# A change to a kernel

A Trainium2 kernel in raw Bass. Each change is traced through the code before it is run; then its result is given, and at the end why.

## The inputs

From the reference program:

~~~python
D_MODEL = 1024
BATCH = 1
SEQ = 256
DEPTH = 2
GRID_W = 64
CTX_LEN = 256
N_MIXERS = 3
D_FF = 2816
N_MOD = 9
EPS = 1e-6
SSD_D_INNER = 2 * D_MODEL
SSD_HEAD_DIM = 64
SSD_N_HEADS = SSD_D_INNER // SSD_HEAD_DIM
SSD_N_GROUPS = 4
SSD_D_STATE = 128
SSD_CONV_W = 5
SSD_CHUNK = 128
SSD_GN = SSD_N_GROUPS * SSD_D_STATE
SSD_CONV_DIM = SSD_D_INNER + 2 * SSD_GN
SSD_IN_DIM = SSD_D_INNER + SSD_CONV_DIM + 2 * SSD_N_HEADS
POOL_WINDOWS = (2, 4, 8, 16)
POOL_GROUPS = 4
POOL_GROUP_DIM = D_MODEL // POOL_GROUPS
HY_ORDER = 2
HY_SHORT_W = 3
HY_EMB_DIM = 33
HY_BANDS = (HY_EMB_DIM - 1) // 2
HY_FILTER_HIDDEN = 64
HY_MAX_DECAY = math.log(1e-2) / 0.3
HY_MIN_DECAY = math.log(1e-2) / 1.5
MIX_WIDTH = 2 * D_MODEL
HEAD_DIM = 128
HGRN_WIDTH = MIX_WIDTH // 2
NSA_WIDTH = MIX_WIDTH - HGRN_WIDTH
HGRN_HEADS = HGRN_WIDTH // HEAD_DIM
NSA_HEADS = NSA_WIDTH // HEAD_DIM
NSA_KV_GROUPS = 2
NSA_HEADS_PER_GROUP = NSA_HEADS // NSA_KV_GROUPS
KV_WIDTH = NSA_KV_GROUPS * HEAD_DIM
def setup_inputs(seed=0):
    out = dict(first_inputs(seed))
    for name, value in second_inputs(seed + 1).items():
        if name != "x":
            out[name + "_2"] = value
    return out
def setup_inputs(seed=0):
    import zlib
    import numpy as np
    out = dict(_drawn_inputs(seed))
    spreads = {}
    factors = {'pool_b': 3.416, 'cmp_pos_k_2': 8.0, 'cmp_b1_k_2': 64.0, 'cmp_b1_v_2': 8.0}
    for name, (base, spread) in spreads.items():
        noise = np.random.default_rng([zlib.crc32(name.encode()), seed]).standard_normal(out[name].shape)
        drawn = base * np.exp(spread * noise) if base else spread * noise
        out[name] = __import__('jax').numpy.asarray(drawn.astype(out[name].dtype))
    for name, factor in factors.items():
        out[name] = (out[name] * factor).astype(out[name].dtype)
    return out
~~~

## The kernel

This version passes the check below. Parts that the changes do not touch are left out, as marked.

~~~python
from contextlib import ExitStack
import numpy as np
import concourse.bass as bass
from concourse import mybir
F32 = mybir.dt.float32
F32R = mybir.dt.float32r
U8 = mybir.dt.uint8
ALU = mybir.AluOpType
ACT = mybir.ActivationFunctionType
AX = mybir.AxisListType
P = 128
T = 256
TT = T // P
# ... lines 14 to 36 left out
CMP_BLOCK, CMP_STRIDE = 32, 16
NCMP = (T - CMP_BLOCK) // CMP_STRIDE + 1
ROT = 32
THETA = 500000.0
SCALE = 128 ** -0.5
NEG = -1e30
# ... lines 43 to 46 left out
BOTH_PAIRS = 5 * D // 512
# ... lines 48 to 85 left out
ROW_TILES = 5
LAST_ROWS = 62
def shape_constants():
    ident = np.eye(P, dtype=np.float32)
# ... lines 90 to 97 stand in the diff
    cmp_mask = np.full((TT, P, 16), NEG, np.float32)
    cmp_mask[:, :, :NCMP] = np.where(ends[None, :] <= t[:, None], 0.0, NEG).reshape(TT, P, NCMP)
    inv = np.float32(THETA) ** (np.float32(-2.0) * np.arange(ROT // 2, dtype=np.float32) / np.float32(ROT))
    def rope(pos):
        ang = pos.astype(np.float32)[None, :] * inv[:, None]
        return np.tile(np.cos(ang), (2, 1)).astype(np.float32), np.tile(np.sin(ang), (2, 1)).astype(np.float32)
    cos_t, sin_t = rope(t)
    cos_e, sin_e = rope(ends)
    rot = np.zeros((ROT, ROT), np.float32)
    half = ROT // 2
    for i in range(half):
        rot[half + i, i] = -1.0
        rot[i, half + i] = 1.0
    wide = np.zeros((P, 2 * T + 32 + ROT), np.float32)
# ... lines 112 to 118 stand in the diff
    levels[:, len(LEVELS) - 1] = s == l
    rows = T // GRID_W
    pool = np.zeros((len(WINDOWS), T, T), np.float32)
    for g, w in enumerate(WINDOWS):
        r_of, c_of = t // GRID_W, t % GRID_W
        for o in range(T):
# ... lines 125 to 128 left out
            pool[g, inside, o] = np.float32(1.0) / np.float32((r1 - r0) * (c1 - c0))
        pool[g] -= np.eye(T, dtype=np.float32)
    return f32, levels.reshape(P, -1), pool
def two_block_kernel(nc, a, out):
    ctx = ExitStack()
    with ctx:
        base = 16512
        KIB = 1024
        top = [base]
        def fixed(name, shape, dt=F32):
            nbytes = int(np.prod(shape[1:])) * (1 if dt == U8 else 4)
# ... lines 140 to 152 left out
        NCONST = P + 2 * T + P + 32 + 2 * T + 32 + ROT
        consts = fixed("consts", [P, NCONST])
# ... lines 155 to 171 left out
        def over(name, shape, off, dt=F32):
            assert off + int(np.prod(shape[1:])) * (1 if dt == U8 else 4) <= room, (name, off, room)
            return nc.alloc_sbuf_tensor_at(name, shape, dt, offset=region + off)
# ... lines 175 to 181 left out
        both = streams[:, :, 0:2 * KB * T].rearrange("p s (h k t) -> p s h k t", h=2, k=KB)
# ... lines 183 to 198 left out
        tokc = over("tok_cols", [P, 4, TT, 64], 12 * KIB)
# ... lines 200 to 208 left out
        cpad = [over(f"conv_pad{i}", [P, 2, 2, T + 2 * PAD], 80 * KIB + 4224 * i) for i in range(2)]
        xsil = nc.alloc_sbuf_tensor_at("x_silu", [P, 2, 2, T], F32, offset=scratch_at)
        cacc = nc.alloc_sbuf_tensor_at("conv_acc", [P, 2, 2, T], F32, offset=scratch_at + 4 * KIB)
        qb = over("q_bcast", [P, EH, T], 32 * KIB)
# ... lines 213 to 221 stand in the diff
        pool_m = over("pool_m", [P, 2 * len(WINDOWS), T], 48 * KIB)
        pq = over("pool_q", [P, TT, len(WINDOWS), T], 56 * KIB)
        ps_cols = over("pool_cols", [P, 2, KB], 64 * KIB)
# ... lines 225 to 253 left out
        pt1 = over("pt_keys1", [P, H2, P], 80 * KIB)
        ptc = over("pt_cmp", [P, H2, T], 16 * KIB)
        prc = over("p_cmp", [P, TT, H2, 16], 84 * KIB)
        y_out = over("y_out", [P, KB, T], 72 * KIB)
# ... lines 258 to 264 stand in the diff
        _o += 32
        cos_t, sin_t = consts[0:ROT, _o:_o + T], consts[0:ROT, _o + T:_o + 2 * T]
        _o += 2 * T
        cos_e, sin_e = consts[0:ROT, _o:_o + 16], consts[0:ROT, _o + 16:_o + 32]
        rot = consts[0:ROT, _o + 32:_o + 32 + ROT]
        def col(name):
# ... lines 271 to 276 stand in the diff
                sem[name] = ctx.enter_context(nc.semaphore(name))
        make("consts_in", "rows_in", "x_in", "mask_in", "w2_in", "ssd_in", "pool_in", "set_up")
        landed = [ctx.enter_context(nc.semaphore(f"chunk_in{i}")) for i in range(SLOTS)]
        lo_done = [ctx.enter_context(nc.semaphore(f"lo_done{i}")) for i in range(SLOTS)]
        ada_in = [ctx.enter_context(nc.semaphore(f"ada_in{i}")) for i in range(ADA_FIRST)]
        make("hi_done", "chunk_used",
             "ada_half", "ada_done", "ada_rows", "ada_acc", "ada_turned", "mods_done", "silu_c",
             "cols_turned", "cols_done", "x_turned", "x_done",
             "squares", "stat_done", "root_done", "fold_cols", "fold_sum", "final_root", "final_recip", "final_spread", "recip_done", "rstd_spread", "scaled", "u_hi_done", "u_done",
             "silu_done", "mult_done", "h_hi_done", "h_done", "y_done",
# ... lines 287 to 293 stand in the diff
             "hgrn_step_v", "hgrn_step_a", "scan_done", "av_done", "o_kept", "o_sq", "o_stat", "o_root", "o_recip", "o_rstd",
             "o_gated", "fin_hi_done", "fin_done", "roped", "rope_done", "win_made", "win_hi_done", "win_done", "cmp_parts", "cmp_summed",
             "cmp_silu", "cmp_out", "cmp_kept", "cmp_rot", "cmp_ready", "c_score", "c_diff", "c_exp", "c_prob",
             "c_turned", "c_kept", "c_av", "score_done", "score_max", "score_exp", "prob_done", "p_turned",
# ... lines 298 to 300 left out
        S = sem
# ... lines 302 to 346 left out
        def _(sp):
# ... lines 348 to 378 left out
            for name, (t, at, n) in ROWS.items():
                sp.dma_start(rows[at:at + n, t, :], row_src[name]).then_inc(S["rows_in"], 16)
# ... lines 381 to 418 left out
        def _(pool):
# ... lines 420 to 462 left out
            for t, h0, h1, kept in ((0, 0, 3 * EH, 6), (0, 3 * EH, HEADS, 8), (1, 0, 2 * EH, 8), (1, 2 * EH, HEADS, 8)):
                pool.wait_ge(S["lat_kept"], kept)
                pool.wait_ge(S["state_done"], 2 * (3 + t))
                pool.tensor_tensor(y[:, t, HP * h0:HP * h1].rearrange("p (h q) -> p h q", q=HP),
                                   xl_tok[:, t, HP * h0:HP * h1].rearrange("p (h q) -> p h q", q=HP),
                                   dcol[:, h0:h1].unsqueeze(2).to_broadcast([P, h1 - h0, HP]), ALU.mult)\
                    .then_inc(S["skip_done"], 1)
            pool.wait_ge(S["q_stored"], 16)
            for gd in range(2 * GROUPS):
                grp, d = gd // 2, gd % 2
                for part in range(2):
                    if gd == 0:
                        pool.wait_ge(*((S["state_done"], 2 * GROUPS), (S["conv_done"], 12))[part])
                    elif gd == 1:
                        pool.wait_ge(S["off_done"], 4 * GROUPS)
                    else:
                        pool.wait_ge(S["seg_done"], 2 * (gd - 1) + part + 1)
# ... lines 480 to 490 left out
            for l in range(DEPTH):
# ... lines 492 to 494 left out
                for lev, half in enumerate(LEVELS):
# ... lines 496 to 499 left out
                    ref = hv_[:, :, 0, half - 1:half].to_broadcast([P, H2 * T // (2 * half), half])
                    pool.tensor_tensor(bv[:, :, 1, :], hv_[:, :, 1, :], ref, ALU.subtract).then_inc(S["lev_diff"], 1)
                    pool.tensor_tensor(bv[:, :, 0, :], ref, hv_[:, :, 0, :], ALU.subtract).then_inc(S["lev_diff"], 1)
                pool.wait_ge(S["av_done"], 4 * (l + 1))
                for kv in range(2):
                    pool.memset(win[kv][:, :, :, NCMP:16], 0.0).then_inc(S["win_made"], 1)
                    for half in range(2):
# ... lines 507 to 509 left out
                        pool.tensor_tensor(win[kv][:, n0:n0 + CMP_STRIDE, :, 0:NCMP], src,
                                           pos.unsqueeze(2).unsqueeze(3).to_broadcast([P, CMP_STRIDE, 2, NCMP]), ALU.add)\
                            .then_inc(S["win_made"], 1)
        @block.tensor
        def _(pe):
# ... lines 515 to 544 left out
            def ada_sums(slots, loads, bk, by_half):
                for slot in slots:
                    pe.wait_ge(ada_in[slot], 16 * loads)
                for k in range(KB):
                    for blk in range(4):
                        strip = 32 * blk
                        at = 512 * (k % 4) + P * blk
# ... lines 552 to 558 left out
            def ada_turn(pair, bk, at, buf):
                pe.wait_ge(S["ada_rows"], pair + 1)
                pe.transpose(bank[bk][:, at:at + P], ada_rows[buf][:, :], ident).then_inc(S["ada_turned"], 1)
# ... lines 562 to 582 left out
            def project(c, bk, uh, ul, u_from=None):
# ... lines 584 to 587 left out
                for blk in range(2):
                    f = slice(blk * P, (blk + 1) * P)
# ... lines 590 to 593 left out
            def project_tokens(c, bk, n, uh, ul):
                take(c)
                wh, wl = chunk(c, KB, n)
                for tile in range(TT):
                    t = slice(tile * P, (tile + 1) * P)
# ... lines 599 to 602 left out
            def ffn(i, beside=None):
# ... lines 604 to 608 left out
                def hidden(c, bk, u_from=None, j=0, between=None):
# ... lines 610 to 614 left out
                    for blk in range(2):
                        if blk and between:
                            between()
                        f = slice(blk * P, (blk + 1) * P)
# ... lines 619 to 622 left out
                def down(c, opens, closes, j=0, hh=h_hi, hl=h_lo):
                    take(c, j)
                    wh, wl = chunk(c, 2, D)
                    for b in range(KB):
                        f = slice(b * P, (b + 1) * P)
# ... lines 628 to 681 left out
            for t in range(ROW_TILES):
                n = P if t < ROW_TILES - 1 else LAST_ROWS
                dst = bank[t // 4][:, (t % 4) * P:(t % 4) * P + n]
                pe.transpose(dst, rows[0:n, t, :], ident[0:n, 0:n]).then_inc(S["cols_turned"], 1)
            pe.wait_ge(S["x_in"], 32)
            for stream in range(2):
                for pr in range(KB // 2):
                    if stream:
                        pe.wait_ge(S["x_done"], pr + 1)
                    for kk in range(2):
                        for tile in range(TT):
                            k = 2 * pr + kk
                            m = pe.transpose(bank[4 + pr][:, kk * T + tile * P:kk * T + (tile + 1) * P],
                                             x_in[stream][:, tile, k * P:(k + 1) * P], ident)
# ... lines 696 to 718 left out
            def xbc(i):
# ... lines 720 to 725 left out
                for blk in range(2):
                    f = slice(blk * P, (blk + 1) * P)
# ... lines 728 to 732 left out
            def turn(i):
# ... lines 734 to 739 left out
                for s in ((1,) if i < 2 else (0, 1)):
# ... lines 741 to 745 left out
                    for tile in range(TT):
                        for blk in range(2):
                            m = pe.transpose(bank[3 - s][:, (2 * tile + blk) * P:(2 * tile + blk + 1) * P],
                                             xsil[:, blk, s, tile * P:(tile + 1) * P], ident)
# ... lines 750 to 759 left out
            for i in range(12):
# ... lines 761 to 763 left out
                if i == 3:
                    pe.wait_ge(S["dt_cols"], 4)
                    pe.wait_ge(S["dt_exp"], 4)
                    for which, slab in enumerate((q_rows, dtt[0], dtt[5], dtt[6])):
                        for tile in range(TT):
                            at = (which * TT + tile) * 64
                            m = pe.transpose(bank[3][:, at:at + 64], slab[64:P, tile * P:(tile + 1) * P],
                                             ident[64:P, 64:P])
# ... lines 772 to 777 left out
            def z_chunk(z):
                if z >= 3:
                    pe.wait_ge(S["z_kept"], z - 2)
# ... lines 781 to 789 left out
            for tile in range(TT):
                for g in range(GROUPS):
                    for d in range(2):
                        if n >= 4:
                            pe.wait_ge(S["off_added"], n - 3)
                        pe.matmul(bank[n % 4][:, :], CT[:, g, tile * P:(tile + 1) * P], hc[:, d, g, :],
                                  start=True, stop=True).then_inc(S["off_done"], 1)
                        n += 1
            pe.wait_ge(S["off_added"], n)
# ... lines 799 to 804 stand in the diff
                m.then_inc(S["cb_done"], 1)
            b_dot_c(0)
            for gd in range(2 * GROUPS):
                g, d = gd // 2, gd % 2
# ... lines 809 to 814 left out
                for h in range(EH):
                    if h % (EH // 2) == 0:
                        pe.wait_ge(S["m_done"], 2 * gd + h // (EH // 2) + 1)
                    for key, m_, parts in ((d, e_long[d], (0, 1)), (1 - d, e_short[d], (1 - d,))):
                        for lt in parts:
                            lhs = m_[:, h, lt * P:(lt + 1) * P] if m_ is e_long[d] else m_[:, h, :]
                            m = pe.matmul(bank[DIAG_BANKS[g % 2][lt]][:, h * HP:(h + 1) * HP], lhs,
                                          xl_tok[:, key, (g * EH + h) * HP:(g * EH + h + 1) * HP],
                                          start=d == 0 and h == 0 and m_ is e_long[d], stop=d == 1,
                                          skip_group_check=True)
                m.then_inc(S["diag_done"], 1)
            pe.wait_ge(S["z_kept"], 8)
            for u in range(INNER // P // 2):
# ... lines 828 to 834 left out
                for kk in range(2):
                    for tile in range(TT):
                        k = 2 * u + kk
                        m = pe.transpose(bank[G_BANKS[u % 4]][:, kk * T + tile * P:kk * T + (tile + 1) * P],
                                         y[:, tile, k * P:(k + 1) * P], ident)
                m.then_inc(S["g_turned"], 1)
            pe.wait_ge(S["y_added"], 2 * GROUPS)
            def out_chunk(c, o, kh, bk, hi, lo):
                take(c)
                wh, wl = chunk(c, KB, 256)
                for blk in range(2):
                    f = slice(blk * P, (blk + 1) * P)
# ... lines 847 to 864 left out
            for g in range(len(WINDOWS)):
                pe.wait_ge(S["u_done"], 8 * NSP["l1_pool"] + 2 * g + 2)
                for tile in range(TT):
                    t = slice(tile * P, (tile + 1) * P)
# ... lines 869 to 884 left out
            def level(l, i):
# ... lines 886 to 899 left out
                else:
                    ka, qa = (hk, hq) if i < 0 else (((qk, scratch)[i % 2]),) * 2
                    for un in range(H2 * TT):
                        h, tile = un // TT, un % TT
                        t = slice(tile * P, (tile + 1) * P)
# ... lines 905 to 907 left out
            def score(l, br, s):
# ... lines 909 to 912 left out
                if s < 2:
                    pe.matmul(ps[:, :].rearrange("p (h s) -> p h s", h=4), ident,
                              causal.unsqueeze(1).to_broadcast([P, 4, P]), start=True, stop=False,
# ... lines 916 to 919 left out
                else:
# ... lines 921 to 924 left out
                    m = pe.matmul(ps[:, :].rearrange("p (h s) -> p h s", h=2)[:, :, P:T], ident,
                                  causal.unsqueeze(1).to_broadcast([P, 2, P]), start=False, stop=True,
                                  skip_group_check=True)
                m.then_inc(S["score_done"], 1)
            def turn_probs(l, br, n):
# ... lines 930 to 934 left out
                for hh in range(4):
                    h = 4 * half + hh
                    src = (pr0[:, h, :], pr1[:, h, 0:P], pr1[:, h, P:T])[part]
                    m = pe.transpose(bank[2 + n % 2][:, hh * P:(hh + 1) * P], src, ident)
                m.then_inc(S["p_turned"], 1)
            def weigh_values(l, br):
# ... lines 941 to 943 left out
                for hp in range(4):
                    f = slice(hp // 2 * P, (hp // 2 + 1) * P)
# ... lines 946 to 950 left out
            def compress(l, i):
# ... lines 952 to 956 left out
                for n in range(CMP_BLOCK // 2):
                    at = (i % 2) * (CMP_BLOCK // 2) + n
                    m = pe.matmul(bank[5 + kv][0:64, 0:256].rearrange("p (r n) -> p r n", r=2),
                                  win_hl[kv][:, at, :, :, :], whl[:, :, c % SLOTS, n * P:(n + 1) * P],
                                  start=at == 0, stop=at == CMP_BLOCK - 1)
                m.then_inc(S["chunk_used"], 1)
            def sum_parts(l, kv):
                pe.wait_ge(S["cmp_parts"], 2 * l + kv + 1)
                n = 0
                for r in range(2):
                    for s in range(2):
                        m = pe.matmul(bank[5 + kv][:, 256:288], cmp_parts[0:64, kv, r * P:(r + 1) * P],
                                      ident[0:64, 32 * s:32 * s + 32], start=n == 0, stop=n == 3)
# ... lines 970 to 978 left out
            for l in range(DEPTH):
                norm_by_token(f"pre{l}")
                if l == 0:
                    pe.wait_ge(S["final_recip"], 1)
                    for tile in range(TT):
                        m = pe.matmul(bank[3][:, tile * P:(tile + 1) * P],
                                      rstd[N["pre0"] % 2][:, 4 + tile:5 + tile].to_broadcast([P, P]), ident,
# ... lines 986 to 1058 left out
                for tile in range(TT):
                    pe.matmul(bank[0][:, tile * P:(tile + 1) * P].rearrange("p (h n) -> p h n", n=16), ident,
                              cmp_mask[tile].unsqueeze(1).to_broadcast([P, H2, 16]), start=True, stop=False,
# ... lines 1062 to 1073 left out
                for hp in range(4):
# ... lines 1075 to 1078 left out
                    for hh in range(2):
                        for tile in range(TT):
                            m = pe.transpose(bank[2 + hp % 2][0:16, hh * T + tile * P:hh * T + (tile + 1) * P],
                                             prc[:, tile, 2 * hp + hh, :], ident)
# ... lines 1083 to 1110 left out
            for tile in range(TT):
                for half in range(2):
                    for k in range(4):
                        m = pe.transpose(bank[4 + 2 * tile + half][:, k * P:(k + 1) * P],
                                         x[:, 4 * half + k, tile * P:(tile + 1) * P], ident)
                    m.then_inc(S["x_out_turned"], 1)
        @block.scalar
        def _(act):
            def hi(c, slot, loads, n=CH, first=False):
# ... lines 1120 to 1122 left out
                nc.scalar.activation(whi[slot][:, 0:n], raw[slot][:, 0:n], ACT.Copy).then_inc(S["hi_done"], 1)
# ... lines 1124 to 1126 left out
            def squares(name, src, ready):
                if name not in ("ctx_f0", "lat_f0", "ctx_ssd"):
                    nc.scalar.activation(root_table[:, :], zero_col[:, :], ACT.Sqrt)
                for k in range(KB):
                    act.wait_ge(S["x_done"], ready(k))
                    nc.scalar.activation(scratch[:, k, :], src[:, k, :], ACT.Square).then_inc(S["squares"], 1)
            def after(stage):
                return lambda k: XD[stage] - KB + k + 1
            def root(name, bk=3):
                n = N[name]
                act.wait_ge(S["stat_done"], n + 1)
                c = slice(0, TT if name in BY_TOKEN else T)
# ... lines 1139 to 1147 left out
            def ffn(i, beside=None):
# ... lines 1149 to 1155 left out
                def h_rounded(j, to=h_hi):
                    act.wait_ge(S["mult_done"], pairs + j)
                    nc.scalar.activation(to[:, :, :].rearrange("p k t -> p (k t)"), hf[:, :], ACT.Copy)\
# ... lines 1159 to 1177 left out
            act.dma_start(consts[:, :], a["shape_consts"]).then_inc(S["consts_in"], 16)
# ... lines 1179 to 1210 left out
            R = slice(64, P)
# ... lines 1212 to 1220 left out
            def lat_keep(xi):
                act.wait_ge(S["turned"], 3 + 2 * xi)
                nc.scalar.activation(xl_tok[:, :, 256 * xi:256 * xi + 256],
                                     bank[3][:, :].rearrange("p (t n) -> p t n", t=TT), ACT.Copy)\
                    .then_inc(S["lat_kept"], 1)
            def state_keep(g):
                for d in range(2):
                    act.wait_ge(S["state_done"], 2 * g + d + 1)
                    nc.scalar.activation(hc[:, d, g, :], bank[d][:, :], ACT.Copy).then_inc(S["state_kept"], 1)
            for i in range(12):
# ... lines 1231 to 1237 left out
                for blk in range(2):
                    nc.scalar.activation(cpad[i % 2][:, blk, 0:ns, PAD:PAD + T],
                                         bank[4 + blk + 2 * (i % 2)][:, 0:ns * T].rearrange("p (s t) -> p s t", s=ns),
                                         ACT.Copy).then_inc(S["conv_in"], 1)
# ... lines 1242 to 1262 left out
            def z_keep(z):
                act.wait_ge(S["chunk_used"], c0 + 14 + z)
                nc.scalar.activation(sz[:, :, 256 * z:256 * z + 256],
                                     bank[4 + z % 3][:, :].rearrange("p (t n) -> p t n", t=TT), ACT.Silu)\
                    .then_inc(S["z_kept"], 1)
# ... lines 1268 to 1271 left out
            def group_squares(g):
                for tile in range(TT):
                    un = 2 * g + tile
# ... lines 1275 to 1281 stand in the diff
                nc.scalar.activation(small[:, 24 + 2 * g0:24 + 2 * g1], small[:, 16 + 2 * g0:16 + 2 * g1], ACT.Sqrt,
                                     bias=EPS, scale=1.0 / 512).then_inc(S["g_root"], 1)
            def g_rounded(u):
                act.wait_ge(S["g_turned"], u + 1)
# ... lines 1286 to 1289 left out
            for gd in range(2 * GROUPS):
                g, d = gd // 2, gd % 2
                for part in range(2):
                    act.wait_ge(S["seg_done"], 2 * gd + part + 1)
                    hs_ = slice(part * EH // 2, (part + 1) * EH // 2)
                    nc.scalar.activation(e_long[d][:, hs_, :], e_long[d][:, hs_, :], ACT.Exp)
                    nc.scalar.activation(e_short[d][:, hs_, :], e_short[d][:, hs_, :], ACT.Exp)\
                        .then_inc(S["e_done"], 1)
                if d == 0:
# ... lines 1299 to 1305 stand in the diff
                if d == 0 and g >= 2:
                    group_squares(g - 2)
            group_squares(GROUPS - 2)
            group_roots(0, GROUPS - 1)
# ... lines 1310 to 1333 left out
            for g in range(len(WINDOWS)):
# ... lines 1335 to 1338 left out
                nc.scalar.activation(pq[:, :, g, :], bank[4 + g][:, :].rearrange("p (t n) -> p t n", t=TT), ACT.Copy)\
# ... lines 1340 to 1346 left out
            for l in range(DEPTH):
# ... lines 1348 to 1360 left out
                dst = ([(hk[:, 2 * i:2 * i + 2, :], ACT.Copy) for i in range(4)]
                       + [(hq[:, 2 * i:2 * i + 2, :], ACT.Copy) for i in range(4)]
                       + [(hv[:, :, 256 * i:256 * i + 256], ACT.Copy) for i in range(4)]
                       + [(kvc[:, i, :, :], ACT.Copy) for i in range(2)] + [(ksw[:, i, :, :], ACT.Copy) for i in range(2)]
                       + [(vsw[:, i, :, :], ACT.Copy) for i in range(2)]
                       + [(nq[:, 2 * i:2 * i + 2, :], ACT.Copy) for i in range(4)] + [(gates[:, :, :], ACT.Sigmoid)]
                       + [(szh[:, 2 * i:2 * i + 2, :], ACT.Silu) for i in range(4)]
                       + [(snz[:, 2 * i:2 * i + 2, :], ACT.Silu) for i in range(4)])
                for i, (into, fn) in enumerate(dst):
# ... lines 1370 to 1391 left out
                    if i == LEVEL_AT(0):
                        act.wait_ge(S["lev_done"], (NL + 1) * l + 2)
                        for b in range(2):
                            nc.scalar.activation(attn_off[:, 4 * b:4 * b + 4, :].rearrange("p h t -> p (h t)"),
                                                 bank[b][:, :], ACT.Copy).then_inc(S["off_kept"], 1)
                    if i == AV_AT:
                        for b in range(4):
                            act.wait_ge(S["av_done"], 4 * l + b + 1)
                            nc.scalar.activation(o_h[:, 2 * b:2 * b + 2, :].rearrange("p h t -> p (h t)"),
                                                 bank[b][:, :], ACT.Copy).then_inc(S["o_kept"], 1)
                            nc.scalar.activation(scratch[:, 2 * b:2 * b + 2, :].rearrange("p h t -> p (h t)"),
                                                 bank[b][:, :], ACT.Square).then_inc(S["o_sq"], 1)
# ... lines 1404 to 1407 left out
                    if i >= AV_AT + 2:
                        kv = i - AV_AT - 2
                        act.wait_ge(S["win_made"], 6 * l + 3 * kv + 3)
                        nc.scalar.activation(win_hi[kv], win[kv][:, :, :, :], ACT.Copy)\
                            .then_inc(S["win_hi_done"], 1)
                def score_exps(br, s):
# ... lines 1414 to 1419 left out
                    for hh, h in enumerate(heads):
                        at = h if s < 2 else H2 + h
                        m = nc.scalar.activation((pr0 if s < 2 else pr1)[:, h, :], bank[s % 2][:, hh * n:(hh + 1) * n],
                                                 ACT.Exp, bias=sums[:, at:at + 1], scale=SCALE,
                                                 accum_out=sums[:, 16 + at:17 + at])
                    m.then_inc(S["score_exp"], 1)
                def keep_turned(br, n):
# ... lines 1427 to 1433 left out
                    nc.scalar.activation(into, bank[2][:, :].rearrange("p (h t) -> p h t", h=4), ACT.Copy)\
                        .then_inc(S["p_kept_a"], 1)
                def parts_keep(kv):
                    act.wait_ge(S["chunk_used"], c0 + 33 + 2 * kv)
                    nc.scalar.activation(cmp_parts[0:64, kv, :], bank[5 + kv][0:64, 0:256], ACT.Copy)\
# ... lines 1439 to 1453 left out
                nc.scalar.activation(kcmp[:, :, :].rearrange("p g n -> p (g n)"), bank[7][:, 0:32], ACT.Copy)\
# ... lines 1455 to 1464 left out
                nc.scalar.activation(vcmp[0:16, :, :].rearrange("p g n -> p (g n)"), bank[5][0:16, 0:256], ACT.Copy)\
# ... lines 1466 to 1471 left out
                for hp in range(4):
                    act.wait_ge(S["c_turned"], 4 * l + hp + 1)
                    nc.scalar.activation(ptc[0:16, 2 * hp:2 * hp + 2, :].rearrange("p h t -> p (h t)"),
                                         bank[2 + hp % 2][0:16, :], ACT.Copy).then_inc(S["c_kept"], 1)
                keep_turned(0, 2)
                keep_turned(0, 4)
                for b in range(4):
                    act.wait_ge(S["o_gated"], 4 * l + b + 1)
                    nc.scalar.activation(fin_hi[:, 2 * b:2 * b + 2, :], scratch[:, 2 * b:2 * b + 2, :], ACT.Copy)\
# ... lines 1481 to 1485 left out
                for hp in range(4):
                    act.wait_ge(S["n_gated"], 4 * l + hp + 1)
                    nc.scalar.activation(fin_hi[:, H2 + 2 * hp:H2 + 2 * hp + 2, :], scratch[:, 2 * hp:2 * hp + 2, :],
                                         ACT.Copy).then_inc(S["fin_hi_done"], 1)
                for o in range(4):
                    for kh in range(2):
                        i = 35 + 2 * o + kh
                        if kh:
                            act.wait_ge(S["chunk_used"], c0 + i + 1)
                            nc.scalar.activation(y_out[:, 2 * o:2 * o + 2, :].rearrange("p k t -> p (k t)"),
                                                 bank[o % 3][:, :], ACT.Copy).then_inc(S["out_kept"], 1)
                            for blk in range(2):
                                nc.scalar.activation(scratch[:, 2 * o + blk, :], bank[o % 3][:, blk * T:(blk + 1) * T],
                                                     ACT.Square).then_inc(S["squares"], 1)
# ... lines 1500 to 1502 left out
            for n in (0, 2):
                act.wait_ge(S["x_out_turned"], n + 1)
                nc.scalar.activation(x_out[:, n // 2, 0:512], bank[4 + n][:, :], ACT.Copy).then_inc(S["x_out_kept"], 1)
        @block.vector
        def _(ve):
# ... lines 1508 to 1511 left out
            def lo(c, n=CH, j=0):
                slot = c % SLOTS
                ve.wait_ge(S["hi_done"], c + 1 + SLOTS * j)
                ve.tensor_tensor(wlo[slot][:, 0:n], raw[slot][:, 0:n], whi[slot][:, 0:n].bitcast(F32), ALU.subtract)\
# ... lines 1516 to 1530 left out
            def modulation(l, s, v):
                ve.wait_ge(S["mods_done"], ADA_CHUNKS * l + 4 * (3 * s + 2))
                at = 8 * (3 * s + 1)
# ... lines 1534 to 1560 left out
            def ada_half(pair, half):
                ve.wait_ge(ada_in[half], 16 * (pair - ADA_FIRST // 2 + 2))
                at = (pair - BOTH_PAIRS) * 6 + 3 * half
                for kk in range(4):
                    k = 4 * half + kk
                    w = ada[half][:, :, :].rearrange("p k n -> p (k n)")[:, 512 * kk:512 * kk + 512]
                    if kk:
                        ve.wait_ge(S["ada_acc"], at + kk)
# ... lines 1569 to 1581 left out
            def ffn(i, beside=None):
# ... lines 1583 to 1629 left out
                at = 8 * (6 * s + 2)
                ve.tensor_scalar(gate[:, :], mods[l][:, at:at + 8, v], 0.5, None, ALU.mult).then_inc(S["dve_step"], 1)
# ... lines 1632 to 1659 left out
            ve.tensor_tensor(mods_all[:, 0:2 * ADA_FIRST, :],
                             bank[0][:, :].rearrange("p (b v) -> p b v", v=32)[:, :, 0:2],
                             cols[:, 0:2 * ADA_FIRST].unsqueeze(2).to_broadcast([P, 2 * ADA_FIRST, 2]), ALU.add)\
# ... lines 1663 to 1666 left out
            def masks():
# ... lines 1668 to 1675 left out
                ve.tensor_tensor(e2, lg, lbc[:, 0, :].unsqueeze(1).to_broadcast([P, 2, H2]), ALU.subtract)\
                    .then_inc(S["lb_diff"], 1)
            def bounds():
# ... lines 1679 to 1683 left out
                ve.tensor_tensor(e2, e2, lbc[:, 0, :].unsqueeze(1).to_broadcast([P, 2, H2]), ALU.mult)\
# ... lines 1685 to 1688 left out
                ve.tensor_tensor(e2[:, 1, :], lbc[:, 0, :], e2[:, 0, :], ALU.subtract).then_inc(S["dve_step"], 1)
# ... lines 1690 to 1713 left out
            R, RF, RB = slice(64, P), slice(64, 96), slice(96, P)
# ... lines 1715 to 1743 left out
            for s in range(2):
                ve.tensor_tensor_scan(t3[:, s * T:(s + 1) * T], ones[R, 0:1].to_broadcast([64, T]),
# ... lines 1746 to 1755 left out
            ve.tensor_tensor(q_rows[RB, :], dtt[1][RB, 0:T], sum_b[:, 0:T], ALU.subtract).then_inc(S["dt_cols"], 2)
# ... lines 1757 to 1760 left out
            ve.tensor_tensor(dtt[4][RB, 0:T], sum_b[:, T:2 * T], dtt[1][RB, T:2 * T], ALU.subtract)\
# ... lines 1762 to 1764 left out
            def ctx_keep(i):
# ... lines 1766 to 1770 left out
                else:
# ... lines 1772 to 1776 left out
                    for d in range(2):
                        for tile in range(TT):
                            h0 = d * HEADS + 4 * xi
                            w = tokc[:, 3, tile, h0:h0 + 4].unsqueeze(2).to_broadcast([P, 4, HP])
# ... lines 1781 to 1807 left out
            for i in range(12):
# ... lines 1809 to 1812 left out
                if i == 3:
                    ve.wait_ge(S["tok_turned"], 1)
                    ve.tensor_copy(tokc[:, :, :, :].rearrange("p w t c -> p (w t c)"), bank[3][:, :])\
# ... lines 1816 to 1819 left out
            for tile in range(TT):
                for g in range(GROUPS):
                    ve.wait_ge(S["skip_done"], (1 + (g == 3), 3 + g // 2)[tile])
                    for d in range(2):
                        h0 = d * HEADS + g * EH
                        yg = y[:, tile, 512 * g:512 * g + 512]
                        ve.wait_ge(S["off_done"], n + 1)
                        ve.tensor_tensor(tmp_off[:, n % 2, :].rearrange("p (h q) -> p h q", q=HP),
                                         bank[n % 4][:, :].rearrange("p (h q) -> p h q", q=HP),
                                         tokc[:, 2, tile, h0:h0 + EH].unsqueeze(2).to_broadcast([P, EH, HP]),
                                         ALU.mult).then_inc(S["off_added"], 1)
                        n += 1
                        ve.wait_ge(S["off_added"], n)
# ... lines 1833 to 1836 left out
            def seg(gd):
# ... lines 1838 to 1840 left out
                if gd == 1:
                    ve.wait_ge(S["seg_done"], 2)
                for h in range(EH):
                    if h % (EH // 2) == 0:
                        part = h // (EH // 2)
# ... lines 1846 to 1861 stand in the diff
                    if h % (EH // 2) == 0:
# ... lines 1863 to 1871 stand in the diff
                ve.wait_ge(S["diag_done"], 2 * g + 2)
                ve.wait_ge(S["z_kept"], 2 * g + 2)
                for tile in range(TT):
                    yg = y[:, tile, 512 * g:512 * g + 512]
# ... lines 1876 to 1888 left out
            def group_norm(g0, g1):
# ... lines 1890 to 1893 left out
                for g in range(g0, g1):
                    for tile in range(TT):
                        yg = y[:, tile, 512 * g:512 * g + 512]
                        at = 16 + 2 * g + tile
                        ve.tensor_scalar(yg, yg, small[:, at:at + 1], None, ALU.mult).then_inc(S["g_norm"], 1)
            def g_rest(k):
                ve.wait_ge(S["g_hi_kept"], k // 2 * 2 + 2)
                ve.scalar_tensor_tensor(g_lo[:, k, :], bank[G_BANKS[k // 2 % 4]][:, (k % 2) * T:(k % 2 + 1) * T],
                                        col("ssd_norm")[:, k:k + 1], g_hi[:, k, :].bitcast(F32),
                                        ALU.mult, ALU.subtract).then_inc(S["g_ready"], 1)
# ... lines 1904 to 1976 left out
            def rope(t, sin, cos, ps, shape):
                tmp = rtmp[:, 0:shape[1], 0:shape[2]]
                ve.tensor_tensor(tmp, ps, sin.unsqueeze(1).to_broadcast(shape), ALU.mult).then_inc(S["dve_step"], 1)
                ve.tensor_tensor(t, t, cos.unsqueeze(1).to_broadcast(shape), ALU.mult).then_inc(S["dve_step"], 1)
# ... lines 1981 to 1983 left out
            def keep_level(l, i):
# ... lines 1985 to 1989 left out
                for b in range(4):
                    ve.copy_predicated(flat[:, 4 * b:4 * b + 4, :],
                                       level_mask[:, which, :].unsqueeze(1).to_broadcast([P, 4, P]),
                                       bank[b][:, :].rearrange("p (u q) -> p u q", u=4)).then_inc(S["lev_kept"], 1)
            for l in range(DEPTH):
# ... lines 1995 to 2005 left out
                for i in range(NP_):
# ... lines 2007 to 2019 left out
                    if i == NP_ - 1:
                        ve.wait_ge(S["proj_kept"], kept + 27)
                        for b in range(4):
                            hs2 = slice(2 * b, 2 * b + 2)
# ... lines 2024 to 2028 left out
                        for b in range(4):
                            hs2 = slice(2 * b, 2 * b + 2)
# ... lines 2031 to 2038 left out
                    if i == 5:
                        ve.wait_ge(S["hgrn_step_a"], aa + 2)
                        ve.scalar_tensor_tensor(scratch[:, :, :], hk[:, :, :], 0.0, qk[:, :, :], ALU.min, ALU.subtract)\
                            .then_inc(S["hgrn_step_v"], 1)
                        ve.wait_ge(S["hgrn_step_v"], va + 2)
                        ve.tensor_tensor(hk[:, :, :], scratch[:, :, :], hk[:, :, :], ALU.subtract)\
# ... lines 2045 to 2055 left out
                    if i == 7:
                        if l:
                            ve.wait_ge(S["hgrn_step_a"], aa + 5)
                        for h in range(H2):
                            m = ve.tensor_tensor_scan(hb[:, h, :], ones[:, 0:1].to_broadcast([P, T]), scratch[:, h, :],
# ... lines 2061 to 2071 left out
                    if i >= AV_AT + 2:
                        kv = i - AV_AT - 2
                        ve.wait_ge(S["win_hi_done"], 2 * l + kv + 1)
                        ve.tensor_tensor(win_lo[kv], win[kv][:, :, :, :], win_hi[kv].bitcast(F32),
                                         ALU.subtract).then_inc(S["win_done"], 1)
                def score_max(br, s):
                    ve.wait_ge(S["score_done"], 12 * l + 6 * br + s + 1)
                    nh = 4 if s < 2 else 2
                    at = 4 * s if s < 2 else H2 + 2 * (s - 2)
                    ve.tensor_reduce(sums[:, at:at + nh], bank[s % 2][:, :].rearrange("p (h s) -> p h s", h=nh),
                                     AX.X, ALU.max).then_inc(S["dve_step"], 1)
                    ve.wait_ge(S["dve_step"], step())
                    ve.tensor_scalar(sums[:, at:at + nh], sums[:, at:at + nh], -SCALE, None, ALU.mult)\
                        .then_inc(S["score_max"], 1)
                def probs(br, part):
                    nb = 2 * l + br
                    ve.wait_ge(S["score_exp"], 6 * nb + 2 * part + 2)
                    at, n = ((0, H2), (H2, 4), (H2 + 4, 4))[part]
# ... lines 2090 to 2135 left out
                ve.tensor_tensor(pc, pc, c_w.unsqueeze(2).to_broadcast([P, 16, 16]), ALU.mult).then_inc(S["c_prob"], 1)
# ... lines 2137 to 2202 left out
~~~

## The check

Each version is built for the chip and then run in the instruction-level simulator with its race detector on. The run must end, and the outputs must be finite and agree with the reference within bounds. A version can fail by a data race, a semaphore race, a deadlock, NaN or inf, wrong values, a read of memory that it has not written, or a refusal by the build. The simulator fills memory that was never written with NaN and refuses most reads of bytes that still belong to an earlier tile.

## Change 1, to the kernel above

~~~diff
--- before.py
+++ after.py
@@ -90,8 +90,8 @@
     s, l = np.arange(P)[:, None], np.arange(P)[None, :]
     zero = np.zeros((P, P), np.float32)
     neg = lambda ok: np.where(ok, 0.0, NEG).astype(np.float32)
-    mask_f = np.concatenate([neg(l >= s), zero], 1)
-    mask_b = np.concatenate([zero, neg(l <= s)], 1)
+    keep_f = np.concatenate([(l >= s).astype(np.float32), zero], 1)
+    keep_b = np.concatenate([(l <= s).astype(np.float32), zero], 1)
     causal = neg(l <= s)
     t = np.arange(T)
     ends = np.arange(NCMP) * CMP_STRIDE + CMP_BLOCK - 1
@@ -112,7 +112,7 @@
     wide[:ROT, 0:T], wide[:ROT, T:2 * T] = cos_t, sin_t
     wide[:ROT, 2 * T:2 * T + NCMP], wide[:ROT, 2 * T + 16:2 * T + 16 + NCMP] = cos_e, sin_e
     wide[:ROT, 2 * T + 32:] = rot
-    f32 = np.concatenate([ident, mask_f, mask_b, causal, cmp_mask[0], cmp_mask[1], wide], 1)
+    f32 = np.concatenate([ident, keep_f, keep_b, causal, cmp_mask[0], cmp_mask[1], wide], 1)
     levels = np.zeros((P, len(LEVELS), P), np.float32)
     for i, m in enumerate(LEVELS[1:]):
         levels[:, i] = (s // (2 * m) == l // (2 * m)) & (s % (2 * m) < m) & (l % (2 * m) >= m)
@@ -213,9 +213,13 @@
         e_long = [over("e_long0", [P, EH, T], 40 * KIB),
                   nc.alloc_sbuf_tensor_at("e_long1", [P, EH, T], F32, offset=scratch_at)]
         e_short = [over(f"e_short{i}", [P, EH, P], 80 * KIB + 4 * KIB * i) for i in range(2)]
-        cb = over("cb", [P, TT, T], 88 * KIB)
+        cb = over("cb", [P, TT, 3 * P], 8 * KIB)
         q_first = [over(f"q_first{i}", [P, EH // 2, T], (8, 84)[i] * KIB) for i in range(2)]
-        sq_dump = over("sq_dump", [P, TT, 512], 8 * KIB)
+        sq_dump = over("sq_dump", [P, 512], 88 * KIB)
+        cb_flat = cb[:, :, :].rearrange("p a t -> p (a t)")
+        cb_long = [cb_flat[:, 0:T], cb_flat[:, 4 * P:6 * P]]
+        cb_short = [cb_flat[:, 3 * P:4 * P], cb_flat[:, 2 * P:3 * P]]
+        cb_keep_f, cb_off, cb_keep_b = cb[:, :, 0:P], cb[:, :, P:2 * P], cb[:, :, 2 * P:3 * P]
         tmp_off = nc.alloc_sbuf_tensor_at("y_off", [P, 2, 512], F32, offset=scratch_at)
         g_hi = over("g_hi", [P, INNER // P, T], 32 * KIB, F32R)
         g_lo = over("g_lo", [P, INNER // P, T], 16 * KIB, F32R)
@@ -258,7 +262,7 @@
         x_out = over("x_out", [P, TT, D], 24 * KIB)
         ident = consts[:, 0:P]
         rtmp = consts[0:ROT, P:P + 2 * T].rearrange("p (g t) -> p g t", t=T)
-        mask_f, mask_b = consts[:, P:P + T], consts[:, P + T:P + 2 * T]
+        keep_f, keep_b = consts[:, P:2 * P], consts[:, P + T:2 * P + T]
         causal = consts[:, P + 2 * T:2 * P + 2 * T]
         _o = 2 * P + 2 * T
         cmp_mask = [consts[:, _o + 16 * i:_o + 16 * i + 16] for i in range(TT)]
@@ -271,6 +275,8 @@
             tile, at, n = ROWS[name]
             return cols[:, tile * P + at:tile * P + at + n]
         bank = [ctx.enter_context(nc.psum_tensor(f"bank{i}", [P, 512], F32)) for i in range(8)]
+        bank2_blocks = bank[2][:, :].rearrange("p (a t) -> p a t", t=P)
+        bank2_off, bank2_diag = bank2_blocks[:, 1:3, :], bank2_blocks[:, 0:4:3, :]
         sem = {}
         def make(*names):
             for name in names:
@@ -287,7 +293,7 @@
              "dve_step", "act_step")
         make("dt_taken", "dt_exp", "dt_cols", "tok_turned", "tok_done", "q_stored",
              "conv_in", "conv_done", "conv_silu", "turned", "lat_kept", "ctx_kept", "state_done", "state_kept",
-             "skip_done", "off_done", "off_added", "cb_done", "cb_kept", "z_kept", "seg_done", "e_done", "m_done",
+             "skip_done", "off_done", "off_added", "cb_done", "cb_kept", "cb_masked", "z_kept", "seg_done", "e_done", "m_done",
              "diag_done", "y_added", "gated", "g_root", "g_norm", "g_turned", "g_hi_kept", "g_ready")
         make("pool_first", "pool_kept", "pool_done", "pool_cols")
         make("proj_kept", "lev_diff", "lev_exp", "lev_ready", "lev_done", "lev_kept", "off_kept", "attn_zero", "lb_diff", "lb_exp",
@@ -799,6 +805,7 @@
             def b_dot_c(g):
                 if g:
                     pe.wait_ge(S["cb_kept"], g)
+                    pe.wait_ge(S["cb_masked"], 2 * g)
                 for tile in range(TT):
                     m = pe.matmul(bank[2][:, tile * T:(tile + 1) * T], BT[:, g, tile * P:(tile + 1) * P],
                                   CT[:, g, :], start=True, stop=True)
@@ -1275,7 +1282,7 @@
                     act.wait_ge(S["gated"], un + 1)
                     if un:
                         act.wait_ge(S["act_step"], un)
-                    nc.scalar.activation(sq_dump[:, tile, :], y[:, tile, 512 * g:512 * g + 512], ACT.Square,
+                    nc.scalar.activation(sq_dump[:, :], y[:, tile, 512 * g:512 * g + 512], ACT.Square,
                                          accum_out=small[:, 16 + un:17 + un]).then_inc(S["act_step"], 1)
             def group_roots(g0, g1):
                 act.wait_ge(S["act_step"], 2 * g1)
@@ -1299,7 +1306,7 @@
                     act.wait_ge(S["cb_done"], g + 1)
                     if g:
                         act.wait_ge(S["m_done"], 4 * g)
-                    nc.scalar.activation(cb[:, :, :].rearrange("p k t -> p (k t)"), bank[2][:, :], ACT.Copy)\
+                    nc.scalar.activation(cb_off, bank2_off, ACT.Copy)\
                         .then_inc(S["cb_kept"], 1)
                 if gd:
                     z_keep(gd)
@@ -1846,16 +1853,22 @@
                         ve.wait_ge(q_loaded[part] if gd else q_first_loaded[part], 16 * max(gd, 1))
                     at = d * HEADS + g * EH + h
                     q_of = qb[:, h, :] if gd else q_first[h // (EH // 2)][:, h % (EH // 2), :]
-                    ve.scalar_tensor_tensor(e_long[d][:, h, :], q_of, tokc[:, 0, d, at:at + 1],
-                                            mask_b if d else mask_f, ALU.subtract, ALU.min)
+                    ve.tensor_scalar(e_long[d][:, h, :], q_of, tokc[:, 0, d, at:at + 1], 0.0, ALU.subtract, ALU.min)
                     own = slice(P * (1 - d), P * (2 - d))
-                    m = ve.scalar_tensor_tensor(e_short[d][:, h, :], q_of[:, own], tokc[:, 0, 1 - d, at:at + 1],
-                                                mask_b[:, P:T] if d else mask_f[:, 0:P], ALU.subtract, ALU.min)
+                    m = ve.tensor_scalar(e_short[d][:, h, :], q_of[:, own], tokc[:, 0, 1 - d, at:at + 1], 0.0,
+                                         ALU.subtract, ALU.min)
                     if h % (EH // 2) == EH // 2 - 1:
                         m.then_inc(S["seg_done"], 1)
             def decay(gd):
                 g, d = gd // 2, gd % 2
-                own = slice(P * (1 - d), P * (2 - d))
+                if d == 0:
+                    ve.wait_ge(S["cb_done"], g + 1)
+                    if g == 0:
+                        ve.wait_ge(S["seg_done"], 2)
+                    for kept_, keep in ((cb_keep_f, keep_f), (cb_keep_b, keep_b)):
+                        ve.tensor_tensor(kept_, bank2_diag, keep.unsqueeze(1).to_broadcast([P, TT, P]), ALU.mult)\
+                            .then_inc(S["cb_masked"], 1)
+                ve.wait_ge(S["cb_masked"], 2 * (g + 1))
                 ve.wait_ge(S["cb_kept"], g + 1)
                 for h in range(EH):
                     part = h // (EH // 2)
@@ -1863,9 +1876,9 @@
                         ve.wait_ge(S["e_done"], 2 * gd + part + 1)
                     at = d * HEADS + g * EH + h
                     ve.scalar_tensor_tensor(e_long[d][:, h, :], e_long[d][:, h, :], tokc[:, 1, d, at:at + 1],
-                                            cb[:, d, :], ALU.mult, ALU.mult)
+                                            cb_long[d], ALU.mult, ALU.mult)
                     m = ve.scalar_tensor_tensor(e_short[d][:, h, :], e_short[d][:, h, :],
-                                                tokc[:, 1, 1 - d, at:at + 1], cb[:, 1 - d, own], ALU.mult, ALU.mult)
+                                                tokc[:, 1, 1 - d, at:at + 1], cb_short[d], ALU.mult, ALU.mult)
                     if h % (EH // 2) == EH // 2 - 1:
                         m.then_inc(S["m_done"], 1)
             def add_diag(g):
~~~

### Trace

1. Hunks in order.
   - Constants: `mask_f/mask_b` (0/NEG) become `keep_f/keep_b` (1/0), with the diagonal block first in both.
   - `f32` concatenation: same widths, new names.
   - Buffers: `cb` becomes [P,2,384] at 8 KiB. `sq_dump` becomes [P,512] at 88 KiB. Views `cb_long`, `cb_short`, `cb_keep_f`, `cb_off`, `cb_keep_b` are added.
   - Const views: `keep_f` is columns 128..255, `keep_b` is 384..511.
   - PSUM views of bank 2: `bank2_off` is blocks 1 and 2, `bank2_diag` is blocks 0 and 3.
   - Semaphore `cb_masked` is added.
   - PE: `b_dot_c` also waits for `cb_masked`.
   - ACT: squares dump into one slab, and the cb copy takes only `bank2_off`.
   - DVE: `seg` uses `tensor_scalar` with min 0.0. `decay` makes masked diagonal blocks and reads the new views.

2. Do the const views match the array? ident is 0..127, keep_f+zero 128..383, keep_b+zero 384..639. `consts[:, P + T:2 * P + T]` is 384..511, the `(l <= s)` block. `causal` still starts at 640. They match.

3. Does each block land where it is read? `b_dot_c` writes tile s at columns 256s, so bank 2 holds blocks s0l0, s0l1, s1l0, s1l1.
   - `bank2_off` sends s0l1 to flat block 1 and s1l0 to flat block 4.
   - The f-masked diagonals go to flat 0 (s0l0) and 3 (s1l1), and the b-masked ones to flat 2 (s0l0) and 5 (s1l1).
   - `cb_long[0]` is flat 0,1: s0 with l0 f-masked, then l1. The old mask was [neg, zero].
   - `cb_long[1]` is flat 4,5: s1l0, then s1l1 b-masked. The old mask_b was [zero, neg].
   - `cb_short[0]` is flat 3, s1l1 f-masked, with `own` = 128..255.
   - `cb_short[1]` is flat 2, s0l0 b-masked, with `own` = 0..127.
   
   All four agree, and all six blocks are written.

4. Do masked positions blow up? The old value was min(x, NEG), whose exp is 0. The new value is min(x, 0), so exp is at most 1 and finite. Its factor from cb is product × 0 = 0. The kept positions get min(x, 0) as before. No NaN source appears. Pointer scalar plus immediate is an ordinary `tensor_scalar`, and each mask `tensor_tensor` has one PSUM and one SBUF input, which the one-PSUM-input limit permits.

5. Space: `cb` takes 2·384·4 = 3072 bytes, 8..11 KiB. `tokc` starts at 12 KiB, so it is clear. `q_first0` is [P,4,256], 4 KiB at 8..12 KiB, assuming EH = 8, so `cb` lies on it. Its readers are `seg(0)` with h 0..3 on DVE. ACT writes `cb_off` after `seg_done` reaches 2 in the gd=0 loop. DVE writes the masks after `if g == 0: ve.wait_ge(S["seg_done"], 2)`. Both are ordered.

6. `sq_dump` takes 2048 bytes, 88..90 KiB, above `e_short1` (84..88 KiB), on the bytes the old cb held. Consecutive squares now write one slab: unit un waits `act_step >= un`, so unit 1 follows unit 0 and unit 7 follows unit 6. The next users of 88 KiB and 8 KiB are partly in lines left out.

7. Read-after-write on cb: `decay(0)` issues two masks (`cb_masked` 1, 2), then waits for 2 and `cb_kept >= 1`. For g=1 the count is 4, for g=3 it is 8. The wait stands after the increments on the same queue, and it holds for d=1 also.

8. Write-after-read on cb across groups: ACT keeps `m_done >= 4g` before `cb_off`. The DVE masks of g=1 overwrite blocks last read by `decay(1)` on DVE itself, with only `cb_done >= 2` printed in front. DVE is a strict FIFO, and the start of an instruction behind one that is draining is described by the Trainium skill's VectorE page for read-after-write, where stale reads occur. Here an older read stands ahead of the newer write, in program order only. `seg`'s own waits and the call order are left out, so nothing further rests on this.

9. Could PE overwrite bank 2 too early? `b_dot_c(1)` waits `cb_kept >= 1` and `cb_masked >= 2`, meaning the ACT copy and both masks. `b_dot_c(3)` waits 3 and 6. Ordered. A cycle? The masks of g need `cb_done` g+1, which needs masks and copy of g-1. Both sit in `decay(2g-2)` and ACT's iteration 2g-2, earlier in every printed queue. None shows.

10. Are the two readers of bank 2 ordered against each other? Formerly only ACT read bank 2. Now:
    - ACT: `seg_done >= 2gd+2`, `cb_done >= g+1`, `m_done >= 4g`, then reads `bank2_off` on 128 partitions.
    - DVE: `cb_done >= g+1` (and `seg_done >= 2` at g=0), then reads `bank2_diag` twice on 128 partitions.
    
    At g=0 both depend on the same events, `cb_done` 1 and `seg_done` 2. ACT has its part-1 exps in front, but no semaphore connects them to the DVE masks. DVE's `ve.wait_ge(S["cb_kept"], g + 1)` stands after the masks, and ACT never waits for `cb_masked`. For g=1, ACT waits `m_done >= 4`, from `decay(1)`, which precedes the g=1 masks and orders nothing after them. The same holds at g=3.

11. Do disjoint columns rescue it? The Trainium skill's PSUM page says two engines on one bank × quadrant at once raise a collision, reads against reads included, disjoint columns too, and guarding must be by bank × quadrant. Blocks 0,3 and 1,2 are all in the one 2 KiB bank 2, in all four quadrants. The passing code's `g_rest` waits `g_hi_kept` for both halves of a bank, `k // 2 * 2 + 2`, so even k waits past its own half. Here no such wait stands. No byte is written during the overlap, so a detector that compares bytes only would stay silent.

12. Weighing: values, layout, overlaps in SBUF and counts hold in the printed lines. The fault found is the unordered ACT/DVE pair on bank 2, possible from g=0 on. It depends on whether the check counts two reads as a bank conflict. The masks over `q_first0` are closed by the `seg_done` wait. The forecast is a PSUM bank conflict between the `cb_off` copy and the `cb_keep` products.

Verdict before the run: it fails with a data race (chance of passing: 45 in 100).

### Result

The version failed with a data race.

~~~text
PsumBankConflict: PSUM bank conflict (core 0): Activation READ(bank2) and the earlier DVE READ(bank2) both use PSUM bank 2, partitions 0-31, and nothing orders them: the earlier instruction is DVE instruction #615 and engine Activation is only synchronized with DVE instructions through #613.
Prior Instruction I-14662 : DVE TensorTensor out=[dt.float32@cb_127_set+256:[[768, 128], [384, 2], [1, 128]]] in=[dt.float32@bank2_set:[[512, 128], [384, 2], [1, 128]], dt.float32@consts_56_set+384:[[1376, 128], [0, 2], [1, 128]]] op=AluOpType.mult  update:S[cb_masked]++1
Current Instruction I-12430 : ACT Activation wait:S[cb_done]>=1 out=[dt.float32@cb_127_set+128:[[768, 128], [384, 2], [1, 128]]] in=[dt.float32@bank2_set+128:[[512, 128], [1, 256]], 0, 1, 0] func=ActivationFunctionType.Copy  update:S[cb_kept]++1
~~~

## Trying a fix

Step 10 found this fault. Activation I-12430 is the `cb_off` copy and DVE I-14662 the second mask, in-place blocks `cb`+256; both read bank 2. A repair that keeps both of these reads must order them. The `cb_kept` wait ahead of the masks does so and also carries ACT's `m_done >= 4g` to them.

~~~diff
--- before.py
+++ after.py
@@ -1862,4 +1862,5 @@
             def decay(gd):
                 g, d = gd // 2, gd % 2
+                ve.wait_ge(S["cb_kept"], g + 1)
                 if d == 0:
                     ve.wait_ge(S["cb_done"], g + 1)
@@ -1870,5 +1871,4 @@
                             .then_inc(S["cb_masked"], 1)
                 ve.wait_ge(S["cb_masked"], 2 * (g + 1))
-                ve.wait_ge(S["cb_kept"], g + 1)
                 for h in range(EH):
                     part = h // (EH // 2)
~~~

Both masks of every group now follow the ACT copy. The next copy follows the masks through `cb_masked`, PE and `cb_done`. The wait returns to the head of `decay`, where the passing version had it, and ACT waits for no mask, so no cycle appears. The remaining risk is a hidden conflict over the moved `cb` or `sq_dump` with left-out users of 8 or 88 KiB, which seems moderate to small. Chance of passing: 84 in 100.

The patched version passed the check.

The run confirms that the conflict is gone in every group; the patched version was not run on a chip. The patch cures the fault and gives up the overlap of the masks with ACT's copy; the kept `cb_done` wait is now redundant. The masks are not "in-place blocks": they read bank 2 and write `cb`. "ACT waits for no mask" holds within a group up to its copy; for later groups `m_done` and `cb_done` imply earlier masks.

## Why change 1 failed

The Trainium skill's PSUM page gives the rule: two engines may not use one bank × quadrant at once, even for two reads of disjoint columns. Before the change ACT alone read the B·C product, and `decay` waited for `cb_kept` at its head.

The page reports collisions and wrong data on trn2 when such reads overlap, so the failing version can give wrong results on a chip (not run).

The trace in hindsight. The forecast was right. Step 10 decided it by listing both engines' waits and finding none between the readers; step 11 supplied the bank rule.

Two phrases are false. Step 8 says that the masks of g=1 overwrite blocks last read by `decay(1)`. That holds for flat blocks 2 and 5; blocks 0 and 3, which the f mask writes, were last read by `decay(0)`. The reported pair is at g=0, before the masks of g=1, so the verdict does not turn on it. Step 10 says "Formerly only ACT read bank 2". That holds for the B·C product, but DVE already read that bank elsewhere, through `bank[n % 4]` in the `off_done` stage and `bank[b]` in `keep_level`.

Step 12 doubted whether two reads count as a conflict. The message settles that they do.

Steps 6, 8 and 9 touched left-out lines or an unseen call order, and step 5 assumed EH = 8. None of these carries the verdict, and the patched version passed with the new places of `cb` and `sq_dump` unchanged.

To carry over. When a change splits the evacuation of one PSUM bank between ScalarE and VectorE, and both read the same 32-partition quadrant, look for a wait, or a chain of waits, that orders the two readers against each other. A shared wait on the producer does not order them, and disjoint columns do not excuse the overlap.
